# A change to a kernel

A Trainium2 kernel in Tile. Each change is traced through the code before it is run; then its result is given, and at the end why.

## The inputs

From the reference program:

~~~python
D_MODEL = 2048
BATCH = 1
SEQ = 256
DEPTH = 2
DEC_BATCH = 1
DEC_SEQ = 64
PAST_LEN = 256
CHUNK = 64
N_EVEN = (DEPTH + 1) // 2
N_ODD = DEPTH // 2
EPS = 1e-6
SSM_HEAD_DIM = 64
SSM_INNER = D_MODEL
SSM_HEADS = SSM_INNER // SSM_HEAD_DIM
SSM_GROUPS = 4
SSM_STATE = 128
SSM_CONV = 4
SSM_CONV_DIM = SSM_INNER + 2 * SSM_GROUPS * SSM_STATE
ATT_HEAD_DIM = 64
ATT_INNER = D_MODEL
ATT_HEADS = ATT_INNER // ATT_HEAD_DIM
ATT_KV_HEADS = 8
ATT_GROUP = ATT_HEADS // ATT_KV_HEADS
KV_DIM = ATT_KV_HEADS * ATT_HEAD_DIM
WINDOW = 128
CONV_WIDTH = 2 * D_MODEL
SHORT_CONV = 3
EVEN_PROJ = 2 * SSM_INNER + 2 * SSM_GROUPS * SSM_STATE + SSM_HEADS + 2 * ATT_INNER + 2 * KV_DIM
EVEN_MIX = SSM_INNER + ATT_INNER
kernel_name = "hybrid_ssd_swa_shortconv_stream_step"
_drawn_inputs = setup_inputs
def setup_inputs(seed: int = 0) -> dict:
    key = jax.random.key(seed)
    ks = jax.random.split(key, 32)
    def nrm(k, shape, s=1.0):
        return s * jax.random.normal(k, shape, jnp.float32)
    D = D_MODEL
    dt0 = jnp.exp(jax.random.uniform(ks[13], (N_EVEN, SSM_HEADS), jnp.float32, math.log(1e-3), math.log(1e-1)))
    return {
        'x_prompt': nrm(ks[0], (BATCH, SEQ, D)),
        'x_sample': nrm(ks[1], (DEC_BATCH, DEC_SEQ, D)),
        'c_prompt': nrm(ks[2], (BATCH, D)),
        'c_sample': nrm(ks[3], (DEC_BATCH, D)),
        'cache_k': nrm(ks[4], (N_EVEN, DEC_BATCH, WINDOW, ATT_KV_HEADS, ATT_HEAD_DIM)),
        'cache_v': nrm(ks[5], (N_EVEN, DEC_BATCH, WINDOW, ATT_KV_HEADS, ATT_HEAD_DIM)),
        'state_conv_a': nrm(ks[6], (N_EVEN, DEC_BATCH, SSM_CONV - 1, SSM_CONV_DIM)),
        'state_ssm': nrm(ks[7], (N_EVEN, DEC_BATCH, SSM_HEADS, SSM_HEAD_DIM, SSM_STATE), 0.1),
        'state_conv_c': nrm(ks[8], (N_ODD, DEC_BATCH, SHORT_CONV - 1, CONV_WIDTH)),
        'w_ada': nrm(ks[9], (DEPTH, D, 3 * D), D ** -0.5),
        'b_ada': nrm(ks[10], (DEPTH, 3 * D), 0.01),
        'norm_pre': 1.0 + nrm(ks[11], (DEPTH, D), 0.1),
        'norm_post': 1.0 + nrm(ks[12], (DEPTH, D), 0.1),
        'w_in_even': nrm(ks[14], (N_EVEN, D, EVEN_PROJ), D ** -0.5),
        'conv_a_w': nrm(ks[15], (N_EVEN, SSM_CONV, SSM_CONV_DIM), SSM_CONV ** -0.5),
        'conv_a_b': nrm(ks[16], (N_EVEN, SSM_CONV_DIM), 0.1),
        'dt_bias': dt0 + jnp.log(-jnp.expm1(-dt0)),
        'a_log': jnp.log(jax.random.uniform(ks[17], (N_EVEN, SSM_HEADS), jnp.float32, 1.0, 16.0)),
        'd_skip': 1.0 + nrm(ks[18], (N_EVEN, SSM_HEADS), 0.1),
        'norm_ssm': 1.0 + nrm(ks[19], (N_EVEN, SSM_INNER), 0.1),
        'sinks': nrm(ks[20], (N_EVEN, ATT_HEADS)),
        'w_out_even': nrm(ks[21], (N_EVEN, EVEN_MIX, D), EVEN_MIX ** -0.5),
        'w_in_odd': nrm(ks[22], (N_ODD, D, 4 * CONV_WIDTH), D ** -0.5),
        'conv_c_w': nrm(ks[23], (N_ODD, SHORT_CONV, CONV_WIDTH), SHORT_CONV ** -0.5),
        'w_out_odd': nrm(ks[24], (N_ODD, CONV_WIDTH, D), CONV_WIDTH ** -0.5),
    }
def setup_inputs(seed=0):
    import zlib
    import numpy as np
    out = dict(_drawn_inputs(seed))
    spreads = {}
    factors = {'sinks': 8.0}
    for name, (base, spread) in spreads.items():
        noise = np.random.default_rng([zlib.crc32(name.encode()), seed]).standard_normal(out[name].shape)
        drawn = base * np.exp(spread * noise) if base else spread * noise
        out[name] = __import__('jax').numpy.asarray(drawn.astype(out[name].dtype))
    for name, factor in factors.items():
        out[name] = (out[name] * factor).astype(out[name].dtype)
    return out
~~~

## The kernel

This version passes the check below. Parts that the changes do not touch are left out, as marked.

~~~python
from contextlib import ExitStack
import concourse.bass as bass
import concourse.tile as tile
from concourse import mybir
from concourse.masks import make_identity
from concourse._compat import with_exitstack
F32 = mybir.dt.float32
F32R = mybir.dt.float32r
I32 = mybir.dt.int32
AF = mybir.ActivationFunctionType
ALU = mybir.AluOpType
AX = mybir.AxisListType
PSUM = bass.MemoryType.PSUM
D = 2048
KT = D // 128
TP, TS = 256, 64
T = TP + TS
NH = 32
NEG = -1.0e30
EPS = 1e-6
LOOK = 2
# ... lines 22 to 43 stand in the diff
    psm = ctx.enter_context(tc.tile_pool(name="psm", bufs=3, space=PSUM))
    pss = ctx.enter_context(tc.tile_pool(name="pss", bufs=4, space=PSUM))
    psa = ctx.enter_context(tc.tile_pool(name="psa", bufs=1, space=PSUM))
    dram = ctx.enter_context(tc.tile_pool(name="dram", bufs=1, space=bass.MemoryType.DRAM))
    wk = ctx.enter_context(tc.tile_pool(name="wk", bufs=2))
    ev = ExitStack()
    sp = [ev.enter_context(tc.tile_pool(name="spe", bufs=SPE)), 512]
    def gtile(name, dt=F32):
        return act.tile([128, 4, T], dt, tag="G", name=name)
    def stile(shape, name):
        t = sp[0].tile([128, sp[1]], F32, tag="S", name=name)
        n = 1
        for d in shape[1:]:
            n *= d
        t = t[:, 0:n]
        if len(shape) == 3:
            t = t.rearrange("p (a b) -> p a b", a=shape[1])
        return t[0 : shape[0]]
    def mmps(name):
        return psm.tile([128, T], F32, tag="mm", name=name)
    def sps(shape, name):
        return pss.tile(shape, F32, tag="sm", name=name)
    def load(name, ap, pool=None, eng=None):
        t = (pool or const).tile(list(ap.shape), F32, name=name)
        (eng or nc.sync).dma_start(t, ap)
# ... lines 69 to 82 stand in the diff
    gpre = load("gpre", i["gpreT"], eng=G)
    gpost = load("gpost", i["gpostT"], eng=G)
# ... lines 85 to 90 stand in the diff
    G.affine_select(tri, ones, pattern=[[1, 128]], base=0, channel_multiplier=-1, compare_op=ALU.is_ge, fill=0.0)
    cs = const.tile([128, KT, 32], F32, name="cs")
    V.memset(cs, 0.0)
    S.activation(cs[:, :, 0:2], cT, AF.Silu)
    ep = ev.enter_context(tc.tile_pool(name="ep", bufs=1))
    fold = ep.tile([128, 64], F32, name="fold")
    V.tensor_tensor(fold, ident[:, 0:64], ident[:, 64:128], op=ALU.add)
    es = const.tile([128, 2, 32], F32, name="es")
    V.memset(es, 0.0)
    for s in range(2):
        V.memset(es[:, s, s : s + 1], 1.0)
    jobs, tasks, wait = [], [], [0]
    side = {"gen": None, "rate": 0.0, "due": 0.0}
    def tick():
        if side["gen"]:
            side["due"] += side["rate"]
            while side["due"] >= 1.0:
                side["due"] -= 1.0
                if next(side["gen"], None) is None:
                    side["gen"] = None
                    break
        if tasks:
            wait[0] -= 1
            if wait[0] <= 0:
                step()
    def step():
        w = next(tasks[0], None)
        if w is None:
            tasks.pop(0)
            w = 1
        wait[0] = w
    def run():
        for _ in jobs.pop(0)():
            tick()
    def flush():
        while jobs:
            run()
    def finish_tasks():
        while tasks:
            step()
    def finish_side():
# ... lines 132 to 152 stand in the diff
                    ps = get()
                    xh, xl = h[0][kt // 4][:, kt % 4, :], h[1][kt // 4][:, kt % 4, :]
                    PE.matmul(ps, lhsT=wh[:, n, :], rhs=xh, start=st, stop=False)
                    PE.matmul(ps, lhsT=wh[:, n, :], rhs=xl, start=False, stop=False)
                    PE.matmul(ps, lhsT=wl[:, n, :], rhs=xh, start=False, stop=en)
                    if then:
                        then(ps)
                    if m % 4 == 3:
                        yield
            jobs.append(mm)
            while len(jobs) > LOOK:
                run()
    def once(name, make=mmps):
        got = []
        def get():
            if not got:
                got.append(make(name))
            return got[0]
        return get
    def unit(src, name, h, then):
        get = once("p" + name)
        block(src, "w" + name, [(get, k, k == 0, k == 15, then if k == 15 else None) for k in range(16)], h)
    def pair(src, name, h, k0, then):
        en = []
        for n in range(2):
            get = once(f"p{name}{n}")
            en += [(get, k0 + k, k == 0, k == 7, then[n] if k == 7 else None) for k in range(8)]
        block(src, "w" + name, en, h)
    mod = [const.tile([128, 3, KT, 2], F32, name=f"mod{l}") for l in range(2)]
    ada_ps = {}
    def ada_pe(l, b, sub, make=None, end=True, raw=None):
        if sub == 0:
            ada_ps[b] = make(f"adap{b}")[:, 0:128] if make else psa.tile([128, 128], F32, tag="ada", name=f"adap{l}_{b}")
        ps = ada_ps[b]
        w = raw
        if raw is None:
            w = wp.tile([128, 4, 512], F32, tag="w", name=f"adaw{l}_{b}_{sub}")
            nc.sync.dma_start(w, i["wada"][l, b, sub])
        for k in range(4):
            kt = 4 * sub + k
            for q in range(4):
                PE.matmul(ps[32 * q : 32 * q + 32, :], lhsT=cs[:, kt, :],
                          rhs=(w[k] if raw else w[:, k, :])[:, 128 * q : 128 * q + 128],
# ... lines 196 to 209 stand in the diff
        acc = None
        for n, (l, b, kt) in enumerate(kts):
            fetch(n + AHEAD)
            w = raw.pop(n)
            if kt == 0:
                acc = [stile([128, 512], f"adac{l}_{b}_{s}") for s in range(2)]
            for s in range(2):
                c = cs[:, kt, s : s + 1]
                if kt == 0:
                    V.tensor_scalar(acc[s], w, c, None, op0=ALU.mult)
                else:
                    V.scalar_tensor_tensor(acc[s], w, c, acc[s], op0=ALU.mult, op1=ALU.add)
            if kt == 15:
                ps = psa.tile([128, 128], F32, tag="ada", name=f"adap{l}_{b}")
                for s in range(2):
# ... lines 225 to 235 stand in the diff
        else:
            PE.matmul(pt[:, 0:64], lhsT=row, rhs=fold, start=True, stop=True)
        got = pt.rearrange("p (q s) -> p q s", q=4)[:, :, 0:2]
        if one is not None:
            for m in range(2):
                V.tensor_scalar(mod[0][:, m, one, :], got[:, m, :], bada[:, 0, m, one : one + 1],
                                gpre[:, 0, one : one + 1] if m else 1.0, op0=ALU.add, op1=ALU.mult)
        elif b < 8:
            dst = mod[l][:, 0:2, 2 * b : 2 * b + 2, :]
            bia = bada[:, l, 0:2, 2 * b : 2 * b + 2]
            V.tensor_tensor(dst, got.rearrange("p (m t) s -> p m t s", m=2),
                            bia.unsqueeze(3).to_broadcast([128, 2, 2, 2]), op=ALU.add)
            V.tensor_tensor(dst[:, 1], dst[:, 1],
                            gpre[:, l, 2 * b : 2 * b + 2].unsqueeze(2).to_broadcast([128, 2, 2]),
                            op=ALU.mult)
        else:
            t0 = 4 * (b - 8)
            dst = mod[l][:, 2, t0 : t0 + 4, :]
            V.tensor_tensor(dst, got, bada[:, l, 2, t0 : t0 + 4].unsqueeze(2).to_broadcast([128, 4, 2]),
                            op=ALU.add)
            V.tensor_tensor(dst, dst, gpost[:, l, t0 : t0 + 4].unsqueeze(2).to_broadcast([128, 4, 2]),
                            op=ALU.mult)
    TB = ((0, 0, 128), (128, 0, 128), (192, 64, 64))
    def rstd(ps, n, name, table=False, base=None):
        v = wk.tile([128, 3], F32, tag="rv", name=name + "v")
        vh = wk.tile([128, 3], F32, tag="rh", name=name + "h")
        y = wk.tile([128, 3], F32, tag="ry", name=name + "y")
        t = wk.tile([128, 3], F32, tag="rt", name=name + "t")
        if base is None:
            V.tensor_scalar(v, ps, 1.0 / n, EPS, op0=ALU.mult, op1=ALU.add)
            V.tensor_scalar(vh, ps, -0.5 / n, -0.5 * EPS, op0=ALU.mult, op1=ALU.add)
        else:
            V.scalar_tensor_tensor(v, ps, 1.0 / n, base, op0=ALU.mult, op1=ALU.add)
            V.tensor_scalar(vh, v, -0.5, None, op0=ALU.mult)
        if table:
            S.activation(t, v, AF.Sqrt)
            V.reciprocal(y, t)
        else:
            V.tensor_scalar(t.bitcast(I32), v.bitcast(I32), 1, None, op0=ALU.logical_shift_right)
            V.tensor_scalar(y.bitcast(I32), t.bitcast(I32), -1.0, float(0x5F3759DF), op0=ALU.mult, op1=ALU.add)
        for _ in range(1 if table else 3):
            V.tensor_tensor(t, y, y, op=ALU.mult)
            V.tensor_tensor(t, t, vh, op=ALU.mult)
            V.scalar_tensor_tensor(y, t, 1.5, y, op0=ALU.add, op1=ALU.mult)
        dg = wk.tile([128, 3, 128], F32, tag="dg", name=name + "d", bufs=1)
        pb = sps([128, T], name + "b")
        for b, (t0, c0, n_) in enumerate(TB):
            V.tensor_scalar(dg[:, b, :], ident, y[:, b : b + 1], None, op0=ALU.mult)
            PE.matmul(pb[:, t0 + c0 : t0 + c0 + n_], lhsT=ones, rhs=dg[:, b, c0 : c0 + n_], start=True, stop=True)
        return pb
    def by_token(acc, name, one):
        ps = sps([128, 3], name)
        for b, (t0, _, _) in enumerate(TB):
            PE.matmul(ps[:, b : b + 1], lhsT=acc[:, t0 : t0 + 128], rhs=one, start=True, stop=True)
        return ps
    def mean(ps, n, name):
        b = wk.tile([128, 3], F32, tag="rb", name=name)
        V.tensor_scalar(b, ps, 1.0 / n, EPS, op0=ALU.mult, op1=ALU.add)
        return b
    def sumsq(acc, t, first, name):
        sq = stile([128, T], name)
        S.activation(sq, t, AF.Square)
        if first:
            V.tensor_copy(acc, sq)
        else:
            V.tensor_tensor(acc, acc, sq, op=ALU.add)
    def modulate(xt, rs, l, k0, nk, h):
        for kt in range(k0, k0 + nk):
            g, k = kt // 4, kt % 4
            if k == 0:
                h[0].append(gtile(f"hh{l}_{g}", F32R))
                h[1].append(gtile(f"hl{l}_{g}", F32R))
            t = stile([128, T], f"mt{l}_{kt}")
            for s, a, b in SEGS:
                sc, sh = mod[l][:, 1, kt, s : s + 1], mod[l][:, 0, kt, s : s + 1]
                hi = h[0][g][:, k, a:b]
                V.scalar_tensor_tensor(t[:, a:b], xt[g][:, k, a:b], sc, rs[:, a:b], op0=ALU.mult, op1=ALU.mult)
# ... lines 313 to 360 stand in the diff
                                         ("sinksT", "convaw", "convab", "dskipT", "normssm", "cprev"))
    dtb = ep.tile([64, 1], F32, name="dtb")
    alog = ep.tile([128, NH], F32, name="alog")
    def load_later():
        for p in range(4):
            G.dma_start(kT[p][:, 256:384], i["cachekT"][:, p, :])
        G.dma_start(vt[2], i["cachev"])
        G.memset(dtb, 0.0)
        G.dma_start(dtb[0:32], i["dtb"])
        for t, n in ((sinks, "sinksT"), (cw, "convaw"), (cb, "convab"), (dskip, "dskipT"), (nssm, "normssm"),
                     (cprev, "cprev")):
            G.dma_start(t, i[n])
        G.dma_start(alog, i["alog"].to_broadcast([128, NH]))
    nca = ep.tile([128, 24, 2, 3], F32, name="nca")
    h0 = ([], [])
# ... lines 376 to 401 stand in the diff
            a = dst = acc[g][:, u, :]
        elif g % 2 == 0:
            a = dst = qps[g // 2 - 1][:, :, u, :]
            ps = ps.rearrange("p (c t) -> p c t", c=5)
        else:
# ... lines 407 to 413 stand in the diff
                V.tensor_tensor(kT[u][:, d0 : d0 + s1 - s0], ps[:, s0:s1], a[:, s0:s1], op=ALU.add)
            gate = G.dma_start(o["nk"][:, u, 0, :], kT[u][:, 128:256])
            if u == 0:
                with tc.issue_after(gate.ins):
                    load_later()
            G.dma_start(o["nk"][:, u, 1, :], kT[u][:, 320:448])
            return
        if end and g == 1:
# ... lines 422 to 497 stand in the diff
    side["rate"] = RATE_A
    CH = (
        (0, 0, 64, 0, ((0, 64),)),
        (64, 0, 128, 0, ((0, 128),)),
        (128, 0, 192, 0, ((0, 128), (1, 64))),
        (192, 64, 192, 64, ((0, 128), (1, 128))),
        (256, 256, 192, 0, ((2, 128), (3, 64))),
    )
    STEPS = (((0, 0, 0), (1, 0, 64), (2, 1, 0)), ((3, 0, 0), (4, 1, 0)))
    yah, yal = [None] * 4, [None] * 4
    held, queued = [], [0, 1]
    def attention(p):
        qp, gp = qps.pop(p), gps.pop(p)
        S.activation(gp, gp, AF.Silu)
        ya = gtile(f"ya{p}")
        sk = sinks[:, p, :]
        def scores(st):
            ss = [[sps([128, 2, 256], f"s{p}_{st}{m}{h}") for h in range(2)] for m in range(2)]
            for c, m, c1 in STEPS[st]:
                q0, k0, nk, c0, vb = CH[c]
                for u in range(2):
                    for h in range(2):
                        PE.matmul(ss[m][h][:, u, c1 + c0 : c1 + c0 + nk],
                                  lhsT=qp[64 * h : 64 * h + 64, c, 2 * u : 2 * u + 2, :],
                                  rhs=kT[p][64 * h : 64 * h + 64, k0 : k0 + nk], start=True, stop=True)
            pr = [[stile([128, 2, 256], f"pr{p}_{st}{m}{h}") for h in range(2)] for m in range(2)]
            nc_ = len(STEPS[st])
            mx = wk.tile([128, 3, 4], F32, tag="mx", name=f"mx{p}_{st}")
            pe = wk.tile([128, 3, 4], F32, tag="es", name=f"es{p}_{st}")
            sm = wk.tile([128, 3, 4], F32, tag="sum", name=f"sum{p}_{st}")
            skb = sk.unsqueeze(1).to_broadcast([128, nc_, 4])
            for j, (c, m, c1) in enumerate(STEPS[st]):
                a = c1 + CH[c][3]
                for h in range(2):
                    V.tensor_reduce(mx[:, j, 2 * h : 2 * h + 2], ss[m][h][:, :, a : a + CH[c][2]], axis=AX.X, op=ALU.max)
# ... lines 533 to 535 left out
            V.tensor_tensor(pe, skb, mx, op=ALU.add)
            for j, (c, m, c1) in enumerate(STEPS[st]):
                a = c1 + CH[c][3]
                for u in range(4):
                    S.activation(pr[m][u // 2][:, u % 2, a : a + CH[c][2]], ss[m][u // 2][:, u % 2, a : a + CH[c][2]],
                                 AF.Exp, bias=mx[:, j, u : u + 1], scale=0.125, accum_out=sm[:, j, u : u + 1])
                if CH[c][3]:
                    for h in range(2):
                        G.memset(pr[m][h][:, :, c1:a], 0.0)
            S.activation(pe, pe, AF.Exp)
            V.tensor_tensor(sm, sm, pe, op=ALU.add)
            V.reciprocal(sm, sm)
            for j, (c, m, c1) in enumerate(STEPS[st]):
                a, nk = c1 + CH[c][3], CH[c][2]
                for h in range(2):
                    x = pr[m][h][:, :, a : a + nk]
                    V.tensor_tensor(x, x, sm[:, j, 2 * h : 2 * h + 2].unsqueeze(2).to_broadcast([128, 2, nk]),
                                    op=ALU.mult)
            return pr
        def turn(st, pr):
            pts = {}
            for c, m, c1 in STEPS[st]:
                for n, (_, kk) in enumerate(CH[c][4]):
                    pp = sps([128, 4, 128], f"pt{p}_{c}{n}")
                    for u in range(4):
                        PE.transpose(pp[0:kk, u, :], pr[m][u // 2][:, u % 2, c1 + 128 * n : c1 + 128 * n + kk], ident)
                    pt = stile([128, 4, 128], f"pts{p}_{c}{n}")
                    if (c + n) % 2 == 0:
                        S.activation(pt[0:kk], pp[0:kk], AF.Copy)
                    else:
                        V.tensor_copy(pt[0:kk], pp[0:kk])
                    pts[c, n] = pt
            return pts
        def values(st, pts):
            po = psa.tile([128, 2, 4, 64], F32, tag="ada", name=f"o{p}_{st}")
            po = [po[:, 0], po[:, 1]]
            if len(STEPS[st]) > 2:
                po.append(mmps(f"o{p}_{st}c")[:, 0:256].rearrange("p (u t) -> p u t", u=4))
            for j, (c, _, _) in enumerate(STEPS[st]):
# ... lines 575 to 606 left out
    for p in range(2, 4):
        qps[p] = act.tile([128, 5, 4, 64], F32, tag="G", name=f"q{p}")
        gps[p] = gtile(f"g{p}")
        for r in range(8):
            def then(ps, p=p, r=r):
                if r < 4:
                    S.activation(qps[p][:, :, r, :], ps.rearrange("p (c t) -> p c t", c=5), AF.Copy)
                else:
                    S.activation(gps[p][:, r - 4, :], ps, AF.Copy)
                if r == 7:
                    queued.append(p)
                    tasks.append(attention(p))
            unit(wie[8 * p - 16 + r], f"q{p}{r}", h0, then)
    BL = ((0, 128), (128, 128), (256, 64))
# ... lines 621 to 632 left out
    def time_steps(dtr):
# ... lines 634 to 636 left out
        for b, (t0, nt) in enumerate(BL):
# ... lines 638 to 641 left out
        s_ = stile([128, 3, NH], "sps")
        q_ = stile([128, 3, NH], "spq")
        S.activation(e_, dt, AF.Abs)
        S.activation(e_, e_, AF.Exp, scale=-1.0)
        V.tensor_scalar(s_, e_, 2.0, None, op0=ALU.add)
        V.reciprocal(s_, s_)
        V.tensor_tensor(s_, s_, e_, op=ALU.mult)
        V.tensor_tensor(q_, s_, s_, op=ALU.mult)
# ... lines 650 to 653 left out
        V.tensor_tensor(e_, e_, s_, op=ALU.mult)
        V.scalar_tensor_tensor(dt, dt, 0.0, e_, op0=ALU.max, op1=ALU.add)
# ... lines 656 to 671 left out
        for b, (t0, nt) in enumerate(BL):
            PE.matmul(atp[:, t0 : t0 + nt], lhsT=dta[0:nt, b, :], rhs=tri[0:nt, 0:nt], start=True, stop=True)
        at = stile([32, T], "acumT")
        V.tensor_copy(at, atp)
        G.dma_start(acs_t, at)
        for b, (t0, nt) in enumerate(BL):
            G.dma_start(acs_b[b, :, 0:nt], at[:, t0 : t0 + nt])
    def dt_unit(src, h, then):
        w = wp.tile([128, 16, 128], F32, tag="w", name="wdt")
        nc.sync.dma_start(w, src)
        get = once("pdt")
        for hf in range(2):
            wh = wp.tile([128, 8, 128], F32R, tag="wh", name=f"wdt{hf}")
# ... lines 685 to 687 left out
            def mm(hf=hf, wh=wh):
                ps = get()
                for n in range(8):
                    kt = 8 * hf + n
# ... lines 692 to 703 left out
    def conv(ci, dst):
        def then(ps):
            xp = stile([128, 326], f"xp{ci}")
            G.memset(xp[:, 0:3], 0.0)
            G.tensor_copy(xp[:, 259:262], cprev[:, ci, :])
            S.activation(xp[:, 3:259], ps[:, 0:256], AF.Copy)
            S.activation(xp[:, 262:326], ps[:, 256:320], AF.Copy)
            G.tensor_copy(nca[:, ci, 0, :], xp[:, 256:259])
            G.tensor_copy(nca[:, ci, 1, :], xp[:, 323:326])
            cv = stile([128, 323], f"cv{ci}")
            S.activation(cv, xp[:, 0:323], AF.Identity, scale=cw[:, ci, 0:1], bias=cb[:, ci : ci + 1])
            for n in range(1, 3):
                V.scalar_tensor_tensor(cv, xp[:, n : n + 323], cw[:, ci, n : n + 1], cv, op0=ALU.mult, op1=ALU.add)
            for d0, c0, n in ((0, 0, 256), (256, 259, 64)):
                V.scalar_tensor_tensor(dst[:, d0 : d0 + n], xp[:, c0 + 3 : c0 + 3 + n], cw[:, ci, 3:4],
                                       cv[:, c0 : c0 + n], op0=ALU.mult, op1=ALU.add)
        return then
    ysh, ysl = [None] * 4, [None] * 4
    def ssd(g):
# ... lines 723 to 726 left out
        def fetch(b):
            t0, nt = BL[b]
# ... lines 729 to 735 left out
        def decay(b):
            nt = BL[b][1]
# ... lines 738 to 741 left out
        def inputs(b):
            t0, nt = BL[b]
# ... lines 744 to 759 left out
        def mix(b):
            nt = BL[b][1]
# ... lines 762 to 764 left out
        def outputs(b):
            t0, nt = BL[b]
# ... lines 767 to 787 left out
        def states(b):
            nt = BL[b][1]
# ... lines 790 to 864 left out
    def group_xbc(g):
        bTs[g], cTs[g], xss[g] = stile([128, T], f"bT{g}"), stile([128, T], f"cT{g}"), gtile(f"xs{g}")
        for n in range(6):
            f = conv(16 + g, bTs[g]) if n == 0 else conv(20 + g, cTs[g]) if n == 1 else conv(4 * g + n - 2, xss[g][:, n - 2, :])
            def then(ps, f=f, n=n):
                f(ps)
                if n == 5:
                    tasks.append(ssd(g))
# ... lines 873 to 875 left out
    for n in range(KT):
        def then(ps, n=n):
            if n % 4 == 0:
                ot[n // 4] = gtile(f"o{n // 4}")
            S.activation(ot[n // 4][:, n % 4, :], ps, AF.Copy)
# ... lines 881 to 891 left out
        V.tensor_tensor(t, ps, t, op=ALU.add)
# ... lines 893 to 897 left out
    def add(n, ps):
        t = ot[n // 4][:, n % 4, :]
        V.tensor_tensor(t, ps, t, op=ALU.add)
# ... lines 901 to 923 left out
    def residual(l, xs, each, by):
# ... lines 925 to 930 left out
        sums = by_token(facc, f"rp{l}t", ones[:, 0:1])
# ... lines 932 to 946 left out
    live = {}
# ... lines 948 to 975 left out
    def wc_block(j):
        en = []
# ... lines 978 to 982 left out
    def square(n, t):
        sq = stile([128, T], f"x1q{n}")
        S.activation(sq, t, AF.Square)
        PE.matmul(pq, lhsT=ones, rhs=sq, start=n == 0, stop=n == KT - 1)
    def more(n=1):
        for _ in range(n):
# ... lines 989 to 993 left out
    row = stile([1, T], "x1row")
    V.tensor_copy(row, pq[0:1, :])
    sums = by_token(row, "r1t", ones[0:1, 0:1])
# ... lines 997 to 1004 left out
    for c in range(32):
# ... lines 1006 to 1018 left out
        if c == 15:
            for n in range(KT):
                def then(ps, n=n):
                    if n % 4 == 0:
                        ot[n // 4] = gtile(f"oo{n // 4}")
                    S.activation(ot[n // 4][:, n % 4, :], ps, AF.Copy)
# ... lines 1025 to 1037 left out
def _layout(a):
# ... lines 1039 to 1041 left out
    def units(w, cols):
# ... lines 1043 to 1051 left out
    tiles = [[2 * b, 2 * b + 1, 16 + 2 * b, 17 + 2 * b] for b in range(8)]
    tiles += [[32 + 4 * b + n for n in range(4)] for b in range(4)]
    w = a["w_ada"].reshape(2, 4, 4, 128, 48, 128)
    r["wada"] = c(w[:, :, :, :, tiles, :].transpose(0, 4, 1, 3, 2, 5, 6)).reshape(2, 12, 4, 128, 4, 512)
# ... lines 1056 to 1063 left out
    k0, v0, g0 = q0 + 2048, q0 + 2560, q0 + 3072
# ... lines 1065 to 1117 left out
def kernel(**inputs):
# ... lines 1119 to 1123 left out
    ins = {n: nc.dram_tensor(f"in_{n}", a.shape, F32, kind="ExternalInput").ap() for n, a in arrays.items()}
# ... lines 1125 to 1131 left out
    nk = r["nk"].transpose(2, 3, 1, 0).reshape(2, 1, 1, 128, 8, 64)
# ... lines 1133 to 1136 left out
    first, second = ([c(v[s]) for v in (nk, nv, nca, nssm, ncc)] for s in range(2))
    return (c(y[None, :TP]), c(y[None, TP:]), *first, *second)
~~~

## The check

Each version is built for the chip and then run in the instruction-level simulator with its race detector on. The run must end, and the outputs must be finite and agree with the reference within bounds. A version can fail by a data race, a semaphore race, a deadlock, NaN or inf, wrong values, a read of memory that it has not written, or a refusal by the build. The simulator fills memory that was never written with NaN and refuses most reads of bytes that still belong to an earlier tile. Tile gives a tile its slot at its first write; tiles of one tag take their slots in the order in which the code first writes them, while other ready work may be reordered; a deadlock over slots is found when the kernel is built. The race detector takes semaphore waits and drains, with what follows from them, as order. Queue order serves between TensorE's matmuls and transposes, except in the row-tile case below; on another engine it does not order a compute instruction's write after an earlier compute instruction's read, whatever the distance. It also counts as data races, when nothing orders them, two engines on one PSUM bank and 32-partition quadrant, reads included; two matmuls from different row tiles of one tiling mode into one bank and quadrant; and two Pool instructions in which different Q7 cores both read or both write the same 16 partitions, the cores being counted from each operand's start partition. A wait on an engine's compute instruction covers its earlier compute instructions. Most reads of SBUF or PSUM bytes last written under another tensor's name are refused, padding included.

## Change 1, to the kernel above

~~~diff
--- before.py
+++ after.py
@@ -22,22 +22,24 @@
 SPE = 19
 WAIT_S, WAIT_T = 6, 2
 AHEAD = 3
+WARM = 12
 RATE_0, RATE_A, RATE_B, RATE_C, RATE_D = 0.36, 0.55, 0.2, 0.6, 0.14
 SEGS = ((0, 0, TP), (1, TP, T))
 @with_exitstack
 def hybrid_stream_step(ctx: ExitStack, tc: tile.TileContext, i, o):
     nc = tc.nc
-    V, S, G = nc.vector, nc.scalar, nc.gpsimd
     pin = [False]
-    class PE:
-        @staticmethod
-        def matmul(*a, **k):
-            ins = nc.tensor.matmul(*a, **k)
-            return tc.keep_in_program_order(ins) if pin[0] else ins
-        @staticmethod
-        def transpose(*a, **k):
-            ins = nc.tensor.transpose(*a, **k)
-            return tc.keep_in_program_order(ins) if pin[0] else ins
+    class Engine:
+        def __init__(self, eng):
+            self.eng = eng
+        def __getattr__(self, name):
+            f = getattr(self.eng, name)
+            def call(*a, **k):
+                ins = f(*a, **k)
+                return tc.keep_in_program_order(ins) if pin[0] else ins
+            return call
+    V, S, PE, SP = Engine(nc.vector), Engine(nc.scalar), Engine(nc.tensor), Engine(nc.sync)
+    G = nc.gpsimd
     const = ctx.enter_context(tc.tile_pool(name="const", bufs=1))
     wp = ctx.enter_context(tc.tile_pool(name="wp", bufs=3))
     act = ctx.enter_context(tc.tile_pool(name="act", bufs=21))
@@ -69,14 +71,14 @@
         return t
     cT = load("cT", i["cT"])
     xin = [gtile(f"x{g}") for g in range(4)]
-    for g in range(4):
-        nc.sync.dma_start(xin[g], i["xT"][:, 4 * g : 4 * g + 4, :])
+    for k0, nk in ((0, 4), (4, 4), (8, 4), (12, 2), (14, 2)):
+        nc.sync.dma_start(xin[k0 // 4][:, k0 % 4 : k0 % 4 + nk, :], i["xT"][:, k0 : k0 + nk, :])
     w0 = [act.tile([128, 4, 256], F32, tag="G", name=f"w0_{n}") for n in range(8)]
     for n in range(4):
         nc.sync.dma_start(w0[n], i["wada0"][n])
     early = [wp.tile([128, 16, 128], F32, tag="w", name=f"early{n}") for n in range(2)]
-    for n in range(2):
-        nc.sync.dma_start(early[n][:, 0:8, :], i["ws1"][0][n])
+    for n, k0, nk in ((0, 0, 4), (0, 4, 4), (1, 0, 8)):
+        nc.sync.dma_start(early[n][:, k0 : k0 + nk, :], i["ws1"][0][n][:, k0 : k0 + nk, :])
     for n in range(4, 8):
         nc.sync.dma_start(w0[n], i["wada0"][n])
     bada = load("bada", i["badaT"], eng=G)
@@ -85,6 +87,9 @@
     V.tensor_scalar(bada[:, :, 1, :], bada[:, :, 1, :], 1.0, None, op0=ALU.add)
     ident = const.tile([128, 128], F32, name="ident")
     make_identity(nc, ident)
+    pick = const.tile([128, 5], F32, name="pick")
+    V.memset(pick, 0.0)
+    V.memset(pick[:, 2:3], 1.0)
     ones = const.tile([128, 128], F32, name="ones")
     V.memset(ones, 1.0)
     tri = const.tile([128, 128], F32, name="tri")
@@ -132,21 +137,29 @@
         while side["gen"] and next(side["gen"], None) is not None:
             pass
         side["gen"] = None
-    def split(dst_h, dst_l, src, parts=1):
+    def split(dst_h, dst_l, src, then=None):
         S.activation(dst_h, src, AF.Copy)
-        n = src.shape[1] // parts
-        for m in range(0, src.shape[1], n):
-            V.tensor_tensor(dst_l[:, m : m + n], src[:, m : m + n], dst_h[:, m : m + n].bitcast(F32), op=ALU.subtract)
-    def block(src, name, entries, h, pool=wp, order=None, parts=1):
+        if then:
+            then[0]()
+        V.tensor_tensor(dst_l, src, dst_h.bitcast(F32), op=ALU.subtract)
+        if then:
+            then[1]()
+    def block(src, name, entries, h, pool=wp, order=None, between=None):
         if early:
             w = early.pop(0)
         else:
             w = pool.tile([128, 16 if pool is wp else 8, 128], F32, tag="w" if pool is wp else "G", name=name)
-            nc.sync.dma_start(w[:, 0 : len(entries), :], src)
+            for m, one in enumerate(src if isinstance(src, list) else [src]):
+                n = one.shape[1]
+                SP.dma_start(w[:, n * m : n * m + n, :], one)
         for hf in range(len(entries) // 8):
             wh = wp.tile([128, 8, 128], F32R, tag="wh", name=f"{name}h{hf}")
             wl = wp.tile([128, 8, 128], F32R, tag="wl", name=f"{name}l{hf}")
-            split(wh, wl, w[:, 8 * hf : 8 * hf + 8, :], parts)
+            if between:
+                for m in (0, 4):
+                    split(wh[:, m : m + 4, :], wl[:, m : m + 4, :], w[:, m : m + 4, :], None if m else between)
+            else:
+                split(wh, wl, w[:, 8 * hf : 8 * hf + 8, :])
             def mm(wh=wh, wl=wl, part=entries[8 * hf : 8 * hf + 8]):
                 for m, n in enumerate(order or range(8)):
                     get, kt, st, en, then = part[n]
@@ -196,14 +209,14 @@
                           start=kt == 0, stop=kt == 15)
         if sub == 3 and end:
             ada_end(l, b, ps)
-    def ada_side(blocks):
+    def ada_side(blocks, end=None):
         kts = [(l, b, kt) for l, b in blocks for kt in range(16)]
         raw = {}
         def fetch(n):
             if n < len(kts):
                 l, b, kt = kts[n]
                 raw[n] = stile([128, 512], f"adas{l}_{b}_{kt}")
-                nc.sync.dma_start(raw[n], i["wada"][l, b, kt // 4, :, kt % 4, :])
+                SP.dma_start(raw[n], i["wada"][l, b, kt // 4, :, kt % 4, :])
         for n in range(AHEAD):
             fetch(n)
         yield 1
@@ -225,11 +238,15 @@
                     for q in range(4):
                         PE.matmul(ps[32 * q : 32 * q + 32, :], lhsT=es[:, s, :],
                                   rhs=acc[s][:, 128 * q : 128 * q + 128], start=s == 0, stop=s == 1)
-                ada_end(l, b, ps)
+                (end or ada_end)(l, b, ps)
             yield 1
     def ada_end(l, b, ps, one=None):
+        ada_turn(l, b, ada_row(l, b, ps, one), one)
+    def ada_row(l, b, ps, one=None):
         row = wk.tile([128, 128], F32, tag="arow", name=f"adar{l}_{b}_{one}")
         S.activation(row, ps, AF.Copy)
+        return row
+    def ada_turn(l, b, row, one=None):
         pt = sps([128, 128], f"adat{l}_{b}_{one}")
         if one is None:
             PE.transpose(pt, row, ident)
@@ -313,48 +330,81 @@
                 S.activation(hi, t[:, a:b], AF.Identity, bias=sh)
                 V.scalar_tensor_tensor(h[1][g][:, k, a:b], t[:, a:b], sh, hi.bitcast(F32),
                                        op0=ALU.add, op1=ALU.subtract)
+    pin[0] = True
     S.activation(wk.tile([128, 1], F32, tag="rt", name="table"), cs[:, 0, 0:1], AF.Sqrt, scale=0.0)
     sums = [stile([128, T], f"ss{n}") for n in range(2)]
-    for k in range(KT):
-        sumsq(sums[k % 2], xin[k // 4][:, k % 4, :], k < 2, f"ss0_{k}")
+    warm = mmps("warm")
+    for n in range(WARM):
+        PE.matmul(warm[:, 0:128], lhsT=ones, rhs=xin[0][:, n % 4, 0:128], start=True, stop=True)
+    def xsq(kt, eng):
+        x = xin[kt // 4][:, kt % 4, :]
+        sq = stile([128, T], f"sq{kt}")
+        if eng is S:
+            S.activation(sq, x, AF.Square)
+        else:
+            V.tensor_tensor(sq, x, x, op=ALU.mult)
+        return sq
+    prev = None
+    for kt in range(12):
+        sq = xsq(kt, S)
+        if kt == 1:
+            V.tensor_tensor(sums[0], prev, sq, op=ALU.add)
+        elif kt:
+            V.tensor_tensor(sums[0], sums[0], sq, op=ALU.add)
+        prev = sq
+    sq12, sq14, sq13 = xsq(12, S), xsq(14, S), xsq(13, V)
+    V.tensor_tensor(sums[1], sq13, sq14, op=ALU.add)
+    V.tensor_tensor(sums[1], sums[1], xsq(15, S), op=ALU.add)
+    ss = sps([128, 3], "ss0t")
+    def tokens(sq, first=False, last=False):
+        for b, (t0, _, _) in enumerate(TB):
+            PE.matmul(ss, lhsT=sq[:, t0 : t0 + 128], rhs=pick[:, 2 - b : 5 - b],
+                      start=first and b == 0, stop=last and b == 2)
     def ada_first(t, ks, ps):
         for kt in ks:
             for q in range(2):
                 c = 64 * (kt % 2) + 32 * q
                 PE.matmul(ps[c : c + 32, :], lhsT=cs[:, kt, :],
                           rhs=w0[4 * t + kt // 4][:, kt % 4, 128 * q : 128 * q + 128], start=kt < 2, stop=kt > 13)
-    pin[0] = True
     ps0 = psa.tile([128, 128], F32, tag="ada", name="adaf0")
+    tokens(sums[0], first=True)
+    tokens(sq12)
     ada_first(0, range(4), ps0)
-    base = mean(by_token(sums[0], "ss0a", ones[:, 0:1]), D, "r0m")
-    ss = by_token(sums[1], "ss0t", ones[:, 0:1])
-    ada_first(0, range(4, 16), ps0)
-    rsp = rstd(ss, D, "r0", True, base)
-    ada_end(0, 0, ps0, 0)
+    tokens(sums[1], last=True)
+    ada_first(0, range(4, 8), ps0)
+    rsp = rstd(ss, D, "r0", True)
+    ada_first(0, range(8, 16), ps0)
     rsb = stile([128, T], "rsb")
     def normal(kt, rs):
         x = xin[kt // 4][:, kt % 4, :]
         V.tensor_tensor(x, x, rs, op=ALU.mult)
-    def shifted(kt, h, late=True):
+    def parts(kt):
         g, k = kt // 4, kt % 4
-        if k == 0:
-            h[0].append(gtile(f"hh0_{g}", F32R))
-            h[1].append(gtile(f"hl0_{g}", F32R))
+        if len(h0[0]) == g:
+            h0[0].append(gtile(f"hh0_{g}", F32R))
+            h0[1].append(gtile(f"hl0_{g}", F32R))
+        return [(xin[g][:, k, a:b], h0[0][g][:, k, a:b], h0[1][g][:, k, a:b],
+                 mod[0][:, 1, kt, s : s + 1], mod[0][:, 0, kt, s : s + 1], slice(a, b)) for s, a, b in SEGS]
+    def rounded(kt):
+        for x, hi, lo, sc, sh, _ in parts(kt):
+            S.activation(hi, x, AF.Identity, scale=sc, bias=sh)
+    def shifted(kt):
         t = stile([128, T], f"mt0_{kt}")
-        last = []
-        for s, a, b in SEGS:
-            sc, sh = mod[0][:, 1, kt, s : s + 1], mod[0][:, 0, kt, s : s + 1]
-            x, hi, lo = xin[g][:, k, a:b], h[0][g][:, k, a:b], h[1][g][:, k, a:b]
-            last.append((x, hi, lo, sc, sh, t[:, a:b]))
-            ih = S.activation(hi, x, AF.Identity, scale=sc, bias=sh)
-        for x, hi, lo, sc, sh, ts in last:
-            if late:
-                S.activation(ts, hi.bitcast(F32), AF.Identity, scale=-1.0, bias=sh)
-                il = V.scalar_tensor_tensor(lo, x, sc, ts, op0=ALU.mult, op1=ALU.add)
-            else:
-                V.tensor_scalar(ts, x, sc, sh, op0=ALU.mult, op1=ALU.add)
-                il = V.tensor_tensor(lo, ts, hi.bitcast(F32), op=ALU.subtract)
-        return ih, il
+        rounded(kt)
+        for x, hi, lo, sc, sh, c in parts(kt):
+            S.activation(t[:, c], hi.bitcast(F32), AF.Identity, scale=-1.0, bias=sh)
+        return t
+    def rest(kt, t):
+        for x, hi, lo, sc, sh, c in parts(kt):
+            V.scalar_tensor_tensor(lo, x, sc, t[:, c], op0=ALU.mult, op1=ALU.add)
+    def direct(kt):
+        t = stile([128, T], f"mt0_{kt}")
+        for x, hi, lo, sc, sh, c in parts(kt):
+            V.tensor_scalar(t[:, c], x, sc, sh, op0=ALU.mult, op1=ALU.add)
+        return t
+    def direct_rest(kt, t):
+        for x, hi, lo, sc, sh, c in parts(kt):
+            V.tensor_tensor(lo, t[:, c], hi.bitcast(F32), op=ALU.subtract)
     kT = [stile([128, 448], f"kT{p}") for p in range(4)]
     vt = [stile([128 if n < 3 else 64, 512], f"vt{n}") for n in range(4)]
     sinks, cw, cb, dskip, nssm, cprev = (ep.tile(list(i[n].shape), F32, name=n) for n in
@@ -376,26 +426,37 @@
     acc = [gtile(f"acc{g}") for g in range(2)]
     qps = {p: act.tile([128, 5, 4, 64], F32, tag="G", name=f"q{p}") for p in range(2)}
     gps = {p: gtile(f"g{p}") for p in range(2)}
-    PIECES = ((0, 1), (1, 1), (2, 2), (4, 4), (8, 4), (12, 4))
-    PAIRS = ((), (3, 10), (1, 6, 11, 16), (1, 6, 11, 16), (2, 9), ())
-    DEPTH = (2, 4, 4, 3, 3, 0)
     first = [(0, b, sub) for b in range(1, 7) for sub in range(4)]
-    fetched, begun, carried = [], set(), {}
+    fetched, begun = [], set()
     def ada_fetch(depth):
         while first and len(fetched) < depth:
             q = first.pop(0)
             t = [act.tile([128, 2, 512], F32, tag="G", name=f"adaw{q[1]}_{q[2]}{m}") for m in range(2)]
             for m in range(2):
-                nc.sync.dma_start(t[m], i["wada"][q[0], q[1], q[2]][:, 2 * m : 2 * m + 2, :])
+                SP.dma_start(t[m], i["wada"][q[0], q[1], q[2]][:, 2 * m : 2 * m + 2, :])
             fetched.append((q, [t[k // 2][:, k % 2, :] for k in range(4)]))
-    def ada_pair(depth):
+    todo = []
+    def lag(n, f, *a):
+        todo.append([n, f, a])
+    def known(kts, step, turn=None):
+        got = {}
+        if turn:
+            lag(step, *turn)
+        lag(2 * step, lambda: got.update({kts[0]: shifted(kts[0])}))
+        lag(3 * step, lambda: got.update({kts[1]: shifted(kts[1])}))
+        lag(3 * step, lambda: rest(kts[0], got[kts[0]]))
+        lag(4 * step, lambda: rest(kts[1], got[kts[1]]))
+    def ada_pair(depth, step):
         for _ in range(2):
-            q, raw = fetched.pop(0)
-            ada_pe(*q, raw=raw)
+            (l, b, sub), raw = fetched.pop(0)
+            ada_pe(l, b, sub, raw=raw, end=False)
         ada_fetch(depth)
-        if q[2] == 3:
-            for kt in (2 * q[1], 2 * q[1] + 1):
-                shifted(kt, h0)
+        kts = (2 * b, 2 * b + 1)
+        if sub == 3:
+            known(kts, step, (ada_turn, l, b, ada_row(l, b, ada_ps[b])))
+        else:
+            for n, kt in enumerate(kts):
+                lag((n + 1) * step, normal, kt, rsb)
     def start_unit(n, ps, end):
         g, u = n // 4, n % 4
         if g < 2:
@@ -407,7 +468,10 @@
             a = dst = gps[g // 2 - 1][:, u, :]
         if n not in begun:
             begun.add(n)
-            S.activation(a, ps, AF.Copy)
+            if n < 16 and n % 3 == 2:
+                V.tensor_copy(a, ps)
+            else:
+                S.activation(a, ps, AF.Copy)
             return
         if end and g == 0:
             for s0, s1, d0 in ((0, 256, 0), (256, 320, 384)):
@@ -422,76 +486,89 @@
             dst = stile([128, T], f"vT{u}")
         V.tensor_tensor(dst, ps, a, op=ALU.add)
         if end and g == 1:
-            for m, t0, nt in ((0, 0, 128), (1, 128, 128), (3, 256, 64)):
-                pt = sps([128, 128], f"vp{u}_{m}")
-                PE.transpose(pt[0:nt, :], dst[:, t0 : t0 + nt], ident)
-                S.activation(vt[m][:, 128 * u : 128 * u + 128], pt[0:nt, :], AF.Copy)
-    normal(0, rsp)
-    behind = shifted(0, h0, False)
-    normal(1, rsp)
-    S.activation(rsb, rsp, AF.Copy)
-    banks = [0]
+            def turn(u=u, dst=dst):
+                for m, t0, nt in ((0, 0, 128), (1, 128, 128), (3, 256, 64)):
+                    pt = sps([128, 128], f"vp{u}_{m}")
+                    PE.transpose(pt[0:nt, :], dst[:, t0 : t0 + nt], ident)
+                    S.activation(vt[m][:, 128 * u : 128 * u + 128], pt[0:nt, :], AF.Copy)
+            lag(1, turn)
+    banks, seen = [0], [0]
     def bank(name):
         banks[0] += 1
         return mmps(name) if banks[0] % 5 < 3 else sps([128, T], name)
-    for j, (k0, nk) in enumerate(PIECES):
-        nxt = PIECES[j + 1] if j + 1 < len(PIECES) else None
-        pairs, seen = list(PAIRS[j]), [0]
-        if j:
-            ada_fetch(DEPTH[j])
-        def then(n, ps, j=j, nxt=nxt, pairs=pairs, seen=seen):
-            c = seen[0]
-            seen[0] += 1
-            if not (j == 0 and n >= 20):
-                start_unit(n, ps, j == len(PIECES) - 1)
-            if j == 0 and c == 10:
-                ps1 = psa.tile([128, 128], F32, tag="ada", name="adaf1")
-                ada_first(1, range(16), ps1)
-                ada_end(0, 0, ps1, 1)
-                shifted(1, h0, False)
-                ada_fetch(DEPTH[1])
-            if c == 2 and nxt and j > 1:
-                for kt in range(nxt[0], nxt[0] + nxt[1]):
-                    normal(kt, rsb)
-            if c == 13 and j == 0:
-                for kt in (2, 3):
-                    normal(kt, rsb)
-            if pairs and c >= pairs[0]:
-                pairs.pop(0)
-                ada_pair(DEPTH[j])
-            if j == 2 and c == 8:
-                side["gen"], side["rate"] = ada_side([(0, 7)]), RATE_0
-            if j == 4 and c == 16:
-                finish_side()
-                for kt in (14, 15):
-                    shifted(kt, h0)
-        src = i["ws1"][k0] if nk == 1 else i["ws2"] if nk == 2 else i["ws4"][k0 // 4 - 1]
-        nu = 8 if nk == 1 else 16 // nk
-        order = [nk * u + k for k in range(nk) for u in range(8 // nk)]
-        groups = list(range(24 // nu))
-        if j == 1:
-            groups, order = [2, 0, 1], None
-        for g in groups:
-            en = []
-            for u in range(nu):
-                n = nu * g + u
-                keep = n >= 20 and j < 2
-                if keep and j:
-                    get = carried[n]
-                else:
-                    get = once(f"s{j}_{n}", bank)
-                    carried[n] = get
-                en += [(get, k0 + k, k == 0 and not (keep and j), k == nk - 1 and not (keep and j == 0),
-                        (lambda ps, n=n, f=then: f(n, ps)) if k == nk - 1 else None) for k in range(nk)]
-            with ExitStack() as behind_:
-                if j == 0 and g:
-                    for q in behind:
-                        behind_.enter_context(tc.issue_after(q.ins))
-                block(src[g], f"ws{j}{g}", en, h0, wp, [4, 5, 6, 7, 0, 1, 2, 3] if j == 1 and g == 2 else order,
-                      2 if j == 0 and g == 0 else 1)
-            if j == 0 and g == 0:
-                ada_fetch(DEPTH[0])
+    def then(n, ps, end, plan):
+        start_unit(n, ps, end)
+        seen[0] += 1
+        now = [t for t in todo if t[0] <= 1]
+        for t in todo:
+            t[0] -= 1
+        todo[:] = [t for t in todo if t[0] > 0]
+        for _, f, a in now:
+            f(*a)
+        for f in plan.get(seen[0], ()):
+            f()
+    def products(src, name, units, kts, plan, end=False, **how):
+        by_kt = isinstance(src, list)
+        get = {n: once(f"s{name}_{n}", bank) for n in units}
+        en = [(get[n], k, k == kts[0], k == kts[-1],
+               (lambda ps, n=n: then(n, ps, end, plan)) if k == kts[-1] else None)
+              for n, k in ([(n, k) for k in kts for n in units] if by_kt else [(n, k) for n in units for k in kts])]
+        block(src, "ws" + name, en, h0, wp, **how)
+    row0 = ada_row(0, 0, ps0, 0)
+    normal(0, rsp)
+    ada_turn(0, 0, row0, 0)
+    t0 = direct(0)
+    tile1 = {}
+    def later_first(ks):
+        if 0 in ks:
+            tile1["ps"] = psa.tile([128, 128], F32, tag="ada", name="adaf1")
+        ada_first(1, ks, tile1["ps"])
+        if 15 in ks:
+            row = ada_row(0, 0, tile1["ps"], 1)
+            lag(1, ada_turn, 0, 0, row, 1)
+            lag(2, lambda: tile1.update(t=direct(1)))
+            lag(2, rounded, 1)
+            lag(4, lambda: direct_rest(1, tile1["t"]))
+    plan = {1: [lambda: S.activation(rsb, rsp, AF.Copy)], 2: [lambda: normal(1, rsb)],
+            6: [lambda: later_first(range(8))], 10: [lambda: later_first(range(8, 16))],
+            24: [lambda: ada_pair(2, 2)], 32: [lambda: ada_pair(4, 2)]}
+    w1 = i["ws1"]
+    products(w1[0][0], "a0", range(8), [0], plan,
+             between=(lambda: rounded(0), lambda: direct_rest(0, t0)))
+    products(w1[0][1], "a1", range(8, 16), [0], plan)
+    products([w1[k][2][:, 0:4, :] for k in range(2)], "b0", range(16, 20), [0, 1], plan)
+    products([w1[k][2][:, 4:8, :] for k in range(2)], "b1", range(20, 24), [0, 1], plan, order=[0, 4, 1, 5, 2, 6, 3, 7])
+    ada_fetch(2)
+    products(w1[1][0], "c0", range(8), [1], plan)
+    ada_fetch(4)
+    products(w1[1][1], "c1", range(8, 16), [1], plan)
+    def side_end(l, b, ps):
+        row = ada_row(l, b, ps)
+        lag(1, ada_turn, l, b, row)
+    def side7():
+        side["gen"], side["rate"] = ada_side([(0, 7)], side_end), RATE_0
+    def end7():
+        finish_side()
+        for n, kt in enumerate((14, 15)):
+            lag(n, normal, kt, rsb)
+        known((14, 15), 1)
+    for k0, nk, at, lead in ((2, 2, (3, 8, 13, 18), 4), (4, 4, (2, 7, 12, 17), 4), (8, 4, (4, 12), 3), (12, 4, (), 0)):
+        base = 40 + 24 * (0, 1, 2, 3)[(2, 4, 8, 12).index(k0)]
+        plan = {base + c: [lambda lead=lead: ada_pair(lead, 1)] for c in at}
+        if k0 == 2:
+            plan[base + 12] = [side7]
+        if k0 == 8:
+            plan[base + 17] = [end7]
+        nu = 16 // nk
+        src = i["ws2"] if nk == 2 else i["ws4"][k0 // 4 - 1]
+        for g in range(24 // nu):
+            products(src[g], f"{k0}_{g}", range(nu * g, nu * g + nu), list(range(k0, k0 + nk)), plan, k0 == 12,
+                     order=[nk * u + k for k in range(nk) for u in range(8 // nk)])
+            if g == 0:
+                ada_fetch(lead)
     flush()
+    while todo:
+        todo.pop(0)[1]()
     pin[0] = False
     side["gen"] = ada_side([(0, b) for b in range(8, 12)] + [(1, b) for b in range(5)])
     later = [(1, b, sub) for b in range(5, 8) for sub in range(4)]
~~~

### Trace

1. Hunks in order.
 - Header: `WARM = 12`; an `Engine` wrapper so that V, S, PE and SP are all pinned while `pin[0]` holds; G stays raw.
 - Loads: xT in five pieces, early[0] in two.
 - `pick` [128,5] in const.
 - `split`/`block`: `between`, list sources, SP DMAs (tags w, wh, wl).
 - `ada_side` takes `end`; `ada_end` becomes `ada_row` (wk tag arow) plus `ada_turn` (pss).
 - Prologue: `pin` earlier, warm matmuls (psm), new squares (tag S), one accumulated `ss` bank, `rounded`/`direct`/`rest`.
 - Pairs: `lag`, `known`, `todo`; some PSUM copies on V; `vp` transposes put through `lag`.
 - Main loop rebuilt as `products` with plans keyed by `seen`.

2. Wrapper. `__getattr__` runs only for names other than `eng`, so V.tensor_tensor and the rest reach the engine. `eng is S` compares wrapper objects and works.

3. `ss`. Does every square enter once? `sums[0]` holds kt 0 to 11 (`prev` + sq1, then each next), sq12 stands alone, and `sums[1]` = 13+14+15. In `tokens`, `pick[:, 2-b : 5-b]` has its one at column b for b = 0, 1, 2. Each matmul writes all three columns over 128 partitions. Only the first has start; the Trainium skill's PSUM page says later ones add where the bit is set, and the first set the bits of all three columns. The interleaved `ada_first` writes a psa bank, so it clears nothing here. `pick` is fully written by memset first. `rstd` without base reads `ss` and adds EPS once. Values hold.

4. Warm bank. `warm[:, 0:128]` reads ones and xin[0], both written. Nobody reads it; later psm tiles are written over every column that is read, before it is read.

5. Units. a0 and a1 cover 0..15 at kt 0, b0 and b1 cover 16..23 at kt 0 and 1, c0 and c1 cover 0..15 at kt 1. In b0 the source list puts kt 0 of units 16..19 in w[0:4] and kt 1 in w[4:8]; entries run k outer, n inner, which matches. b1 order 0,4,1,5 pairs the same unit. Later phases keep index nk*u+k. Every (unit, kt) product appears once.

6. Is h written before it is read in code order? `rounded(0)` and `direct_rest(0)` run in block a0, before its job. `then` counts: a 1..16, b 17..24, c 25..40. A lag of n, at least 1, set from a plan at s fires at s+n. At 10, `later_first(8..16)` sets turn at 11, `direct(1)` and `rounded(1)` at 12, the rest at 14; b0 first reads kt 1 after 16. `normal(1)` is at 2, after rsb at 1. The pair at 24 sets normals at 26 and 28; the pair at 32 sets turn 34, shifted 36 and 38, rest 38 and 40. Phase 2 starts after 40: just in time.
 Middle: keys 43, 48, 53, 58 end with rest(7) at 62, before 65. Phase 4: 66, 71, 76, 81 end at 85, before 89. Phase 8: 92 and 100 end at 104; end7 at 105 gives normals at 106, shifted 107 and 108, rest(15) at 109, before 113.

7. Are pairs supplied? 24 subs, 12 pairs: 24, 32, four, four, two. Jobs lag by LOOK=2: block c1 runs b1, when four are fetched by `ada_fetch(4)`. The pair at 24 leaves two; c0's run reaches 32, pops two and refetches four.

8. With four engines pinned, one tag exceeding its slots would deadlock. Tag G, 21 slots:
 - Before b0 runs: x 4, h 2, acc 2, q0 and g0 make 10, plus 4 ada tiles. w0[0..3] ended in the prologue and w0[4..7] at seen 10.
 - After `ada_fetch(4)`: 10 + q1 + 8 = 19; g1 makes 20.
 - At 50, shifted(4) brings hh0_1 and hl0_1. x0 was last read at 40 by rest(3), so x 3 + h 4 + acc/q/g 6 + ada 8 = 21. Exactly full, not over.
 - At 73: x0 and x1 gone, h of group 0 gone: x 2, h 4, 6, 8 = 20.
 - At 102 the ada tiles are consumed.
 The tag fits.

9. Tag ada has one psa slot. Could side7's final matmuls come while a block's sum is open between two pairs? The generator needs 17 steps at 0.36, hence tick 48 (17.28; tick 47 gives 16.92). It starts at 52, the last unit of the third job, whose second tick counts: 7 ticks in phase 2, 24 in phase 4, then tick 17 of phase 8. That is the first tick of job 9, after seen 104. Block 6 is open only from 92 until `ada_row` at 100. No overlap. The `side_end` turn then fires at 105, ahead of shifted(14) at 107. adaf1 starts after row0 read adaf0.

10. Other tags. wh/wl: two queued jobs plus the new one, 3 of 3. w is read within its block, 3 of 3 with the two early ones. PSUM: `bank` gives mm for residues 0, 1, 2; four consecutive units need at most 3 mm and 2 sm, plus one turn tile: within 3 and 4. rsp leaves its slot after seen 1. arow: at most two rows live. Tag S: rsb, two acc, four adas and a few mt; later kT 4, vt 4, vT. Well below 19 as far as printed lines go.

11. Leftovers. `todo.pop(0)[1]()` drops arguments. Would an entry with arguments remain? The last lags are the `turn` closures of units 4..7 at phase 12, which fire by unit 8. The list is empty, so the call never happens.

12. Operands and races. V.tensor_copy reads one PSUM input into SBUF: legal. Split pieces index distinct halves of wh and wl. rsp is read by V, then by S; Tile serializes two engines on one bank. `pick` adds 20 bytes, padded slightly; the full space total includes unseen tiles. Hidden users of the removed `parts` argument or of `carried` cannot be seen.

13. Weighing. No fault follows from the printed lines. The riskiest accesses are the first writes of hh0_1 and hl0_1 from 50 on, taking the 20th and 21st G slots, closed by rest(3) having released x0 at 40; and the side7 psa tile, closed by the row copy at 100. The forecast is a pass, with residual doubt about builder order and unseen slots.

Verdict before the run: it passes the check (chance of passing: 82 in 100).

### Result

The version deadlocked.

~~~text
DeadlockException: Deadlock detected!
Tile adaw6_11_1546 (needed by I-1548, InstDMACopy from kernel.py::38) is waiting for a slot of tag 'G' of pool 'act' (bufs=21); all of that tag's slots are held by acc0_288, acc1_289, adaw5_20_1404, adaw5_21_1405, adaw5_30_1408, adaw5_31_1409, adaw6_00_1541, adaw6_01_1542, adaw6_10_1545, g0_292, g1_293, hh0_0_302, hh0_1_941, hh0_2_1453, hl0_0_303, hl0_1_942, hl0_2_1454, q0_290, q1_291, x2_85, x3_86.
If the tiles on a line above must be live at the same time, raise bufs= for their tag or give some of them another tag.
  line 1203, in kernel: with tile.TileContext(nc) as tc:
~~~

## Trying a fix

The message says that adaw6_11 waits for a G slot while 21 tiles hold them all. hh0_0 and hl0_0 are among them: `unit(wie[8 * p - 16 + r], f"q{p}{r}", h0, then)` reads all sixteen kt later, so no h group ends with its phase. With three groups live the count is x 2, h 6, acc/q/g 6, which leaves 7. The pair at 76 frees the adaw5_0 and adaw5_1 tiles, then `ada_fetch(4)` wants 8 tiles, adaw5_2 to adaw6_1: 22. The next release, the pair at 81, needs weights whose loads stand behind adaw6_11 on pinned SP. The change set this lead of 4 where `DEPTH` had 3. A repair must keep phase 4 at three stages; `bufs` would cost space that left-out lines may use.

~~~diff
--- before.py
+++ after.py
@@ -553,5 +553,5 @@
             lag(n, normal, kt, rsb)
         known((14, 15), 1)
-    for k0, nk, at, lead in ((2, 2, (3, 8, 13, 18), 4), (4, 4, (2, 7, 12, 17), 4), (8, 4, (4, 12), 3), (12, 4, (), 0)):
+    for k0, nk, at, lead in ((2, 2, (3, 8, 13, 18), 4), (4, 4, (2, 7, 12, 17), 3), (8, 4, (4, 12), 3), (12, 4, (), 0)):
         base = 40 + 24 * (0, 1, 2, 3)[(2, 4, 8, 12).index(k0)]
         plan = {base + c: [lambda lead=lead: ada_pair(lead, 1)] for c in at}
~~~

The pair at 66 leaves three stages, or 6 tiles, so the third h group makes 2 + 6 + 6 + 6 = 20. Every pair still finds two stages. x2 ends at 85, and hh0_3 comes at 102 after the last stages are read: 15. Phase 2 stays at 21, which the build already got past. The doubt lies in what the deadlock hid: the side generator's last sum, the tail of the phases and races never yet simulated. Chance of passing: 80 in 100.

The patched version passed the check.

The run confirms the try: with lead 3 in the phase 4 row, the build and the check pass, though the patched version was not run on a chip. The patch cures the shortage and gives up one prefetched stage in that phase. "A repair must keep phase 4 at three stages" is too strict: two would also feed each pair. A larger `bufs` would also meet the count, if the space allows it; no run tested either.

## Why change 1 failed

The message shows the rule: a tile beyond a tag's slots, here 21, must wait, and the wait is a deadlock when every release that could end it stands behind the waiting write. The third h group's first writes already brought the wanted tiles to 22, but that wait ended when the pair at 76 released its tiles. The wait of `adaw6_11` could not end, because the pair at 81 comes on `PE` after a unit whose weights `SP` loads only after `adaw6_11`. A tile counts until its last reader, even one in a later phase, and with `SP` and `PE` pinned a load that waits for a slot also holds back later loads. Before the change `DEPTH = (2, 4, 4, 3, 3, 0)` kept only three subs from the phase of the third h group on.

On a chip. The build stops while the instructions are being ordered, so no program exists and nothing reaches a chip.

The trace in hindsight. Step 8 went wrong: "At 73: x0 and x1 gone, h of group 0 gone: x 2, h 4, 6, 8 = 20." It assumed that a group dies once its start phase has used it, although the later `unit(...)` calls take `h0` whole. With h at 6 the same sum gives 22. Its conclusion "The tag fits." and step 13's "No fault follows from the printed lines." fall with it. Its premise that "one tag exceeding its slots would deadlock" is too strict, since an excess whose next release does not depend on the waiting write only waits. Its count of 21 at seen 50 stands.

The bank count of step 10 is not needed for this deadlock. Step 13 named the group 1 tile at 50 as the riskiest, one phase too early. The patched version changes only the lead of phase 4 and passes.

To carry over. When a change pins engines and prefetches into a tag shared with long-lived tiles, follow each tile to its last reader in later phases, then add up the live set at each new group's first write and at each prefetch. Where it exceeds the slots, check whether the next release depends on work queued behind the waiting write.
